# A change to a kernel

A Trainium2 kernel in raw Bass. Each change is traced through the code before it is run; then its result is given, and at the end why.

## The inputs

From the reference program:

~~~python
D_MODEL = 1024
BATCH = 1
SEQ = 512
DEPTH = 2
HEAD_DIM = 64
N_Q_HEADS = 16
N_KV_HEADS = 4
Q_PER_KV = N_Q_HEADS // N_KV_HEADS
WINDOW = 128
BLOCK = 128
ROPE_THETA = 10000.0
ATTN_Q_W = N_Q_HEADS * HEAD_DIM
ATTN_KV_W = N_KV_HEADS * HEAD_DIM
CONV_DIM = D_MODEL
CONV_WIDTH = 31
IN_COLS = ATTN_Q_W + 2 * ATTN_KV_W + 2 * CONV_DIM + 2 * D_MODEL
N_KEYS = 128
N_EXPERTS = N_KEYS * N_KEYS
N_RET_HEADS = 8
D_KEY = 256
HALF_KEY = D_KEY // 2
TOPK_HALF = 16
TOPK = 16
PEER_CHUNK = 128
EPS = 1e-6
NEG_INF = -1e30
kernel_name = "hybrid_swa_conformer_peer_adaln"
_drawn_inputs = setup_inputs
def setup_inputs(seed: int = 0) -> dict:
    key = jax.random.key(seed)
    ks = jax.random.split(key, 24)
    f32 = jnp.float32
    D = D_MODEL
    def nrm(k, shape, scale):
        return jax.random.normal(k, shape, f32) * scale
    x = jax.random.normal(ks[0], (BATCH, SEQ, D), f32)
    c = jax.random.normal(ks[1], (BATCH, D), f32)
    offset = jax.random.randint(ks[2], (BATCH, 1), 0, 1024, dtype=jnp.int32)
    positions = (jnp.arange(SEQ, dtype=jnp.int32)[None, :] + offset).astype(jnp.int32)
    return {
        "x": x,
        "c": c,
        "positions": positions,
        "ada_w": nrm(ks[3], (DEPTH, D, 6 * D), 0.5 * D ** -0.5),
        "ada_b": nrm(ks[4], (DEPTH, 6 * D), 0.01),
        "norm_mix_g": 1.0 + nrm(ks[5], (DEPTH, D), 0.05),
        "w_in": nrm(ks[6], (DEPTH, D, IN_COLS), D ** -0.5),
        "q_norm_g": 1.0 + nrm(ks[7], (DEPTH, HEAD_DIM), 0.05),
        "k_norm_g": 1.0 + nrm(ks[8], (DEPTH, HEAD_DIM), 0.05),
        "attn_sinks": nrm(ks[9], (DEPTH, N_Q_HEADS), 0.5),
        "w_o_attn": nrm(ks[10], (DEPTH, ATTN_Q_W, D), ATTN_Q_W ** -0.5),
        "conv_w": nrm(ks[11], (DEPTH, CONV_WIDTH, CONV_DIM), CONV_WIDTH ** -0.5),
        "conv_b": nrm(ks[12], (DEPTH, CONV_DIM), 0.01),
        "conv_ln_g": 1.0 + nrm(ks[13], (DEPTH, CONV_DIM), 0.05),
        "conv_ln_b": nrm(ks[14], (DEPTH, CONV_DIM), 0.01),
        "w_o_conv": nrm(ks[15], (DEPTH, CONV_DIM, D), CONV_DIM ** -0.5),
        "w_out": nrm(ks[16], (DEPTH, D, D), D ** -0.5),
        "norm_ffn_g": 1.0 + nrm(ks[17], (DEPTH, D), 0.05),
        "peer_w_query": nrm(ks[18], (DEPTH, D, N_RET_HEADS * D_KEY), D ** -0.5),
        "peer_sub_keys": nrm(ks[19], (DEPTH, N_RET_HEADS, 2, N_KEYS, HALF_KEY), HALF_KEY ** -0.5),
        "peer_u": nrm(ks[20], (DEPTH, N_EXPERTS, D), D ** -0.5),
        "peer_v": nrm(ks[21], (DEPTH, N_EXPERTS, D), 0.5),
    }
def setup_inputs(seed=0):
    import zlib
    import numpy as np
    out = dict(_drawn_inputs(seed))
    spreads = {}
    factors = {'ada_b': 3.225,
     'norm_mix_g': 3.809,
     'q_norm_g': 8.0,
     'k_norm_g': 8.0,
     'attn_sinks': 8.0,
     'conv_b': 8.0,
     'conv_ln_g': 3.986,
     'conv_ln_b': 8.0}
    for name, (base, spread) in spreads.items():
        noise = np.random.default_rng([zlib.crc32(name.encode()), seed]).standard_normal(out[name].shape)
        drawn = base * np.exp(spread * noise) if base else spread * noise
        out[name] = __import__('jax').numpy.asarray(drawn.astype(out[name].dtype))
    for name, factor in factors.items():
        out[name] = (out[name] * factor).astype(out[name].dtype)
    return out
~~~

## The kernel

This version passes the check below. Parts that the changes do not touch are left out, as marked.

~~~python
from contextlib import ExitStack
import numpy as np
import concourse.bass as bass
from concourse import mybir
F32 = mybir.dt.float32
F32R = mybir.dt.float32r
F16 = mybir.dt.float16
U32 = mybir.dt.uint32
I32 = mybir.dt.int32
ALU = mybir.AluOpType
ACT = mybir.ActivationFunctionType
AX = mybir.AxisListType.X
P = 128
DEPTH, D, T = 2, 1024, 512
C = D // P
HEAD, NKV, R = 64, 4, 4
NB = T // P
TAPS = 31
PAD = TAPS - 1
NKEYS = 128
RH, TOPK = 8, 16
EPS = 1e-6
LOWEST = -3.0e38
EARLY = 2
FIRST_GATES = 4
ND = T - P
# ... lines 27 to 30 left out
U_POOL = 4
# ... lines 32 to 39 left out
PART = NKEYS // PARTS
# ... lines 41 to 46 left out
PAIRS = ((0, 3, TOPK), (3, TOPK, 4))
CAND = sum((a1 - a0) * b for a0, a1, b in PAIRS)
# ... lines 49 to 54 stand in the diff
I_AG = 28
I_AO = I_AG + FIRST_GATES
# ... lines 57 to 60 left out
I_QRY = 68
I_U = 84
I_W = I_U + NKEYS
NT = I_W + NKEYS
NE = I_W
# ... lines 66 to 76 left out
PL = O_VB + 1
# ... lines 78 to 95 left out
def dots_by(g):
    sides, between = min(g, HALF_GROUPS) + max(0, g - (STORED + 1) * HALF_GROUPS), min(max(0, g - HALF_GROUPS), STORED * HALF_GROUPS)
    whole = 28 * HALF_GROUPS * 2 + 22 * STORED * HALF_GROUPS
    return DOTS_FIRST + (28 * sides + 22 * between) * DOTS_BY_GROUP // whole
def group_tile(g):
    return C_FIRST + g * C_TILES // GROUPS
K_ID, K_MEAN, K_BLK, K_PERM, K_IOTA, K_MASK, K_INV, K_EPS, K_EPSK, K_EPSQ = 0, 128, 256, 384, 512, 640, 896, 897, 898, 899
NCON = 900
MAGIC = 12582912.0
PI = float(np.float32(3.1415925))
TP1 = 6.28125
TP2 = float(np.float32(0.00193500518798828125))
TP3 = float(2 * np.pi - TP1 - TP2)
def constants():
    k = np.arange(P)
    con = np.zeros((P, NCON), np.float32)
# ... lines 112 to 118 left out
    con[:, K_MASK:K_MASK + 2 * P] = np.where(seen, 0.0, -1e30)
    inv = np.float32(10000.0) ** (-np.arange(0, HEAD, 2, dtype=np.float32) / np.float32(HEAD))
    con[:, K_INV] = np.where(k % HEAD < half, -1.0, 1.0) * inv[k % half]
    con[:, K_EPS] = EPS / D ** 2
    con[:, K_EPSK] = EPS
    con[:, K_EPSQ] = EPS * HEAD
    return con
def build_trunk(nc, stream, u_rows, ada, params_d, keys_d, con_d, x_d, c_d, pos_d, c_scr, g_scr, out_d):
    with ExitStack() as ctx:
        region_base = [nc.sbuf_base]
        def at(name, off_kb, shape, dt=F32):
            return nc.alloc_sbuf_tensor_at(name, shape, dt, offset=off_kb)
        def sem(name):
            return ctx.enter_context(nc.semaphore(name))
        cur = [-(-region_base[0] // 64) * 64]
        def keep(name, shape, dt=F32):
            n = 4
            for d in shape[1:]:
                n *= d
            n = n * mybir.dt.size(dt) // 4
            t = at(name, cur[0], shape, dt)
            cur[0] += -(-n // 64) * 64
            return t
        xT = keep("xT", [P, C, T])
        h_hi_base = cur[0]
# ... lines 144 to 152 stand in the diff
        lp = keep("lp", [P, PL])
        cact = keep("cact", [P, D])
        mv = keep("mv", [P, 3 * C])
        md = keep("md", [P, 6 * C])
        gs = keep("gs", [P, 2, C])
        macc = keep("macc", [P, 4])
        spare = keep("spare", [P, 32])
        st = keep("st", [P, 2, 6, R])
        rs = keep("rs", [P, 2 * NB])
# ... lines 162 to 168 stand in the diff
        sq = keep("sq", [P, 2, T])
        hx = keep("hx", [P, 2, T])
        hs = keep("hs", [P, 2, T])
        sg = keep("sg", [P, 2, T])
        ident_r = keep("ident_r", [P, P], F32R)
        numbers = keep("numbers", [P, P, 2], F16)
        cur[0] = -(-cur[0] // 64) * 64
        base = cur[0]
        KB = 1024
# ... lines 178 to 231 left out
        one_i = at("one_i", base + 74 * KB, [P, 2, GROUP // 2, P, 2], F16)
        one_j = at("one_j", base + 78 * KB, [P, 2, GROUP // 2, P, 2], F16)
        gated_hi = at("gated_hi", base + 82 * KB, [P, 2, GROUP // 2, P, 2], F16)
        gated_lo = at("gated_lo", base + 86 * KB, [P, 2, GROUP // 2, P, 2], F16)
        cg = at("cg", base + 74 * KB, [P, 4, NS + ND])
# ... lines 237 to 249 stand in the diff
        eps = con[:, K_EPS:K_EPS + 1]
        eps_k = con[:, K_EPSK:K_EPSK + 1]
        eps_q = con[:, K_EPSQ:K_EPSQ + 1]
        iota = con[:, K_IOTA:K_IOTA + P]
# ... lines 254 to 259 stand in the diff
        const_in = sem("const_in")
# ... lines 261 to 271 left out
        lay = sem("lay")
# ... lines 273 to 288 left out
        hhi_done = sem("hhi_done")
        h_ready = sem("h_ready")
# ... lines 291 to 339 left out
        c_ev = sem("c_ev")
# ... lines 341 to 343 left out
        cf_hid = sem("cf_hid")
        cf_ready = sem("cf_ready")
        out_st = sem("out_st")
        id_r = sem("id_r")
# ... lines 348 to 351 left out
        h_ev = sem("h_ev")
        ids_in = sem("ids_in")
        row_in = [sem(f"row_in{s}") for s in range(SLOTS)]
        row_used = sem("row_used")
# ... lines 356 to 359 left out
        y_tr = sem("y_tr")
# ... lines 361 to 363 left out
        def _(sp):
# ... lines 365 to 377 left out
            with sp.Fori(0, DEPTH) as l:
# ... lines 379 to 425 left out
                for u in range(U_ROUTE + 4, NKEYS + 4):
                    load(u % 4, l * NT + I_U + u)
                    for hb in range(STORED):
                        at = u - 4 - group_tile((hb + 1) * HALF_GROUPS - 1) - 1
                        for part in range(PARTS * at // STORE_TILES, PARTS * (at + 1) // STORE_TILES) if 0 <= at < STORE_TILES else ():
                            cols = slice(PART * part, PART * part + PART)
# ... lines 432 to 459 left out
        def _(pool):
            nc.gpsimd.memset(spare[:, 20:21], 0.0).then_inc(room, 1)
# ... lines 462 to 487 stand in the diff
                for n in range(SLOTS):
                    gather(n)
                for n in range(SLOTS, 2 * P):
                    pool.wait_ge(room, l * (2 * P - SLOTS) + n - SLOTS + 1)
                    pool.wait_ge(row_used, l * 2 * P + n + 1)
# ... lines 493 to 495 left out
        def _(pe):
            pe.wait_ge(rope_in, 32)
            def token_sums(b, squares, first, last):
                for tt in range(NB):
                    mm = nc.tensor.matmul(ps[:, b, 2 * tt:2 * tt + 2], squares[:, tt * P:(tt + 1) * P],
                                          mean[:, 0:2], start=first and tt == 0, stop=last and tt == NB - 1)
                return mm
            for c in range(C):
                pe.wait_ge(sqx_done, c + 1)
                mm = token_sums(0, x_squares[:, c], c == 0, c == C - 1)
            mm.then_inc(sqx_used, 1)
            with pe.Fori(0, DEPTH) as l:
                def read_no(i):
                    return l * (NE // 2) + i // 2 + 2
                def product(s, g, e, hi, lo, ready=None, chunks=None, t0=0):
                    b, n = s % 2, T - t0
                    if ready is not None:
                        pe.wait_ge(*ready)
                    pe.wait_ge(bank_read[b], e)
                    pe.wait_ge(lo_done, g + 5)
                    for c in range(C):
                        wh, wl = w_hi[:, s, c], w_lo[:, s, c]
                        if chunks is not None:
                            pe.wait_ge(chunks[0], chunks[1] + c + 1)
                        nc.tensor.matmul(ps[:, b, 0:n], wh, hi[:, c, t0:T], start=c == 0, stop=False)
                        nc.tensor.matmul(ps[:, b, 0:n], wh, lo[:, c, t0:T], start=False, stop=False)
                        mm = nc.tensor.matmul(ps[:, b, 0:n], wl, hi[:, c, t0:T], start=False, stop=c == C - 1)
                    mm.then_inc(tile_done, 1)
                def first_pair(i, hi, lo, highs, chunks):
                    for q in range(2):
                        pe.wait_ge(bank_read[q], l * (NE // 2) + i // 2 + 1)
                    pe.wait_ge(lo_done, l * NT + i + 6)
                    for c in range(C):
                        pe.wait_ge(highs[0], highs[1] + c + 1)
                        for q in range(2):
                            nc.tensor.matmul(ps[:, q], w_hi[:, (i + q) % 4, c], hi[:, c], start=c == 0, stop=False)
                            nc.tensor.matmul(ps[:, q], w_lo[:, (i + q) % 4, c], hi[:, c], start=False, stop=False)
                        pe.wait_ge(chunks[0], chunks[1] + c + 1)
                        for q in range(2):
# ... lines 535 to 540 stand in the diff
                    with pe.Fori(i0 // 4, i1 // 4) as r:
                        for s in range(4):
                            product(s, l * NT + 4 * r + s, l * (NE // 2) + 2 * r + s // 2 + 1, hi, lo,
                                    ready if s == 0 else None)
                def spread(b, k):
                    for tt in range(NB):
                        pe.wait_ge(diag_done, NB * k + tt + 1)
                        mm = nc.tensor.matmul(ps[:, b, tt * P:(tt + 1) * P], mean, rstd[:, tt * P:(tt + 1) * P],
                                              start=True, stop=True)
                    mm.then_inc(rs_wide, 1)
                spread(7, 2 * l)
                def feature_sum(k):
                    pe.wait_ge(qsq, l * 10 + k + 1)
                    if k < 2:
                        mm = nc.tensor.matmul(ps[:, 7 - 4 * k], con[:, K_BLK:K_BLK + P], sq[:, k % 2], start=True, stop=True)
                    else:
                        p, r = (k - 2) // R, (k - 2) % R
                        for n in range(NB):
                            col = 2 * NB * R * p + 2 * R * n + 2 * r
                            mm = nc.tensor.matmul(ps[:, 7 - 2 * p, col:col + 2], sq[:, k % 2, n * P:(n + 1) * P],
                                                  con[:, K_BLK:K_BLK + P:HEAD], start=True, stop=True)
                    mm.then_inc(qss, 1)
                def scores(u):
# ... lines 564 to 571 left out
                    for q in range(2):
                        for half in range(2):
                            rows64 = slice(half * HEAD, (half + 1) * HEAD)
                            mm = nc.tensor.matmul(ps[:, 2 + half, q * 256 + own(n):q * 256 + 256],
# ... lines 576 to 670 left out
                def half_scores(hp):
# ... lines 672 to 675 left out
                    pe.wait_ge(bank_read[hp % 2], read_no(I_QRY + hp))
                    for tt in range(NB):
# ... lines 678 to 702 stand in the diff
                        pe.wait_ge(c_ev, l * 2 * GROUPS + 2 * g + q + 1)
                        for t in range(4):
                            two, k = 2 * q + t // 2, t % 2
                            cols = ps[:, 2 + (2 * g + q) % 4, t * P:(t + 1) * P]
                            nc.tensor.matmul(cols, one_i[:, g % 2, two, :, k], gated_hi[:, g % 2, two, :, k],
                                             start=True, stop=False)
                            mm = nc.tensor.matmul(cols, one_i[:, g % 2, two, :, k], gated_lo[:, g % 2, two, :, k],
                                                  start=False, stop=True)
                        mm.then_inc(c_mm, 1)
                u_tiles(0, U_ROUTE)
                g = 0
                for u in range(U_ROUTE, NKEYS):
                    u_tile(u)
                    if u == U_ROUTE + 2:
                        pe.wait_ge(rt_ready, l + 1)
                        for tt in range(1, NB):
                            for k in range(3):
                                mm = nc.tensor.transpose(ps[:, 2 + tt, k * P:(k + 1) * P], routed[:, tt, k], ident)
                            mm.then_inc(rt_tr, 1)
                    while g < GROUPS and group_tile(g) == u:
# ... lines 723 to 756 stand in the diff
                    else:
                        pe.wait_ge(sqx_sum, 4 * l + 4)
                    mm = token_sums(0, x_squares[:, c], c == 0, c == 3)
                mm.then_inc(sqx_used, 1)
        @block.scalar
        def _(act):
            act.wait_ge(c_in, 16)
            nc.scalar.activation(cact[:], cact[:], ACT.Silu).then_inc(c_silu, 1)
            for k, dst in enumerate((sinT, cosT)):
# ... lines 766 to 772 stand in the diff
                nc.scalar.activation(x_squares[:, c], xT[:, c], ACT.Square).then_inc(sqx_done, 1)
# ... lines 774 to 778 left out
            for i in range(2):
                act.wait_ge(loaded[i], 16)
                nc.scalar.copy(w_hi[:, i], raw[:, i]).then_inc(hi_done, 1)
# ... lines 782 to 795 stand in the diff
                def modulated(w):
                    act.wait_ge(lay, 3 * l + w + 2)
                    for c in range(C):
                        n = (2 * l + w) * C + c
                        act.wait_ge(hx_done, n + 1)
                        if c >= 2:
                            act.wait_ge(h_ready, (2 * l + w) * C + c - 1)
# ... lines 803 to 809 stand in the diff
                def sigmoid(tile, dst, buffer_read):
                    act.wait_ge(bank_read[1], buffer_read)
                    act.wait_ge(tile_done, l * NT + tile + 5)
                    nc.scalar.activation(dst, ps[:, 0], ACT.Sigmoid).then_inc(bank_read[0], 1)
                def key_root(k):
                    act.wait_ge(qss, l * 10 + k + 1)
                    nc.scalar.activation(hs[:, k], ps[:, 7 - 4 * k], ACT.Sqrt, scale=1.0 / HEAD, bias=eps_k).then_inc(qrt, 1)
                def query_root(p):
                    act.wait_ge(qss, l * 10 + 2 + R * (p + 1))
                    cols = slice(2 * NB * R * p, 2 * NB * R * (p + 1))
                    nc.scalar.activation(rq[:, p], ps[:, 7 - 2 * p, cols], ACT.Sqrt, bias=eps_q).then_inc(rq_in, 1)
# ... lines 821 to 944 left out
                for m in range(C):
# ... lines 946 to 952 left out
                    nc.scalar.copy(o_hi[:, m], hx[:, m % 2]).then_inc(mrg_hi, 1)
                def updated_square(c):
                    act.wait_ge(bank_read[c % 2], read_no(I_OUT + c))
# ... lines 956 to 958 left out
                for i in range(I_OUT, I_QRY):
                    high_at(i + 2)
                    if i > I_OUT:
                        updated_square(i - 1 - I_OUT)
# ... lines 963 to 969 stand in the diff
                def half_scores_in(hp):
                    act.wait_ge(r_mm, l * 16 + hp + 1)
                    if hp >= 8:
                        act.wait_ge(s_read, l * 8 + hp // 2 - 3)
# ... lines 974 to 979 stand in the diff
                        half_scores_in(i - 1 - I_QRY)
# ... lines 981 to 989 stand in the diff
                    act.wait_ge(tile_done, l * NT + I_U + u + 5)
                    nc.scalar.activation(g_out[:, b], ps[:, b, 0:ND], ACT.Gelu).then_inc(bank_read[b], 1)
                    act.wait_ge(bank_read[b], read_no(I_U + u))
                    act.dma_start(g_scr[u], g_out[:, b]).then_inc(g_st[b], 16)
# ... lines 994 to 1000 stand in the diff
                    u += 1
# ... lines 1002 to 1007 left out
                while u < NKEYS:
# ... lines 1009 to 1011 left out
                    while g < GROUPS and group_tile(g) == u:
# ... lines 1013 to 1015 left out
                        for q in range(2):
# ... lines 1017 to 1023 stand in the diff
                    u += 1
                act.wait_ge(row_used, l * 2 * P + P + 4)
                nc.scalar.activation(a_sp[:], a_sp[:], ACT.Gelu).then_inc(a_gelu, 1)
                for b in range(2):
                    act.wait_ge(g_st[b], (l + 1) * (NKEYS // 2 * 16) + 16)
                nc.scalar.copy(st[:, 0, 4], st[:, 0, 3])
# ... lines 1030 to 1039 stand in the diff
                root_table()
                high_at(NT + 1)
# ... lines 1042 to 1045 left out
        def _(dve):
# ... lines 1047 to 1051 left out
            nc.vector.tensor_copy(numbers[:], iota.rearrange("k (n o) -> k n o", o=1).broadcast_to([P, P, 2])).then_inc(numbered, 1)
# ... lines 1053 to 1104 left out
            def prepare(layer_no):
# ... lines 1106 to 1111 left out
                nc.vector.scalar_tensor_tensor(out=gs[:, 0], in0=md[:, C:2 * C], scalar=1.0, in1=lp[:, 0:C],
                                               op0=ALU.add, op1=ALU.mult).then_inc(lay, 1)
            prepare(0)
            dve.wait_ge(x_in, 16)
            with dve.Fori(0, DEPTH) as l:
                def w_low(i):
                    dve.wait_ge(hi_done, l * NT + i + 1)
                    nc.vector.tensor_tensor(w_lo[:, i % 4], raw[:, i % 4], w_hi[:, i % 4].bitcast(F32),
                                            ALU.subtract).then_inc(lo_done, 1)
                def inverse_roots(k):
# ... lines 1122 to 1124 left out
                    for tt in range(NB):
                        nc.vector.tensor_scalar(rstd[:, tt * P:(tt + 1) * P], ident, rs[:, 2 * tt:2 * tt + 1], None,
                                                ALU.mult).then_inc(diag_done, 1)
                def norm(w):
# ... lines 1129 to 1136 stand in the diff
                        if c >= 2:
                            dve.wait_ge(hs_done, n * C + c - 1)
                        nc.vector.tensor_tensor(hx[:, c % 2], xT[:, c], ps[:, 7 - w], ALU.mult).then_inc(hx_done, 1)
# ... lines 1140 to 1147 left out
                def key_scale(k):
                    dve.wait_ge(qrt, l * 2 + k + 1)
                    nc.vector.reciprocal(hs[:, k], hs[:, k]).then_inc(qrs, 1)
# ... lines 1151 to 1346 left out
                for c in range(C):
# ... lines 1348 to 1352 left out
                    dve.wait_ge(tile_done, l * NT + i + 5)
                    nc.vector.scalar_tensor_tensor(out=xT[:, c], in0=ps[:, c % 2], scalar=md[:, 2 * C + c:2 * C + c + 1],
                                                   in1=xT[:, c], op0=ALU.mult, op1=ALU.add).then_inc(bank_read[c % 2], 1)
# ... lines 1356 to 1358 left out
                    if i == I_OUT + 4:
                        dve.wait_ge(mod_step, l * ADA_ALL + 5 * C + 1)
# ... lines 1361 to 1368 stand in the diff
                lows = [U_POOL]
                spent = [LOW_EVERY]
                def u_low():
# ... lines 1372 to 1379 stand in the diff
                    spent[0] += ns
# ... lines 1381 to 1387 left out
                def dot():
# ... lines 1389 to 1396 stand in the diff
                    def found(r8):
# ... lines 1398 to 1518 left out
                for tt in range(1, NB):
                    dve.wait_ge(rt_tr, l * NBD + tt)
                    cols, gate = slice(P * (tt - 1), P * tt), ps[:, 2 + tt, 2 * P:3 * P]
# ... lines 1522 to 1548 left out
                def weigh(k, r):
                    at_k = dve.snap(4 * r + k)
                    dve.wait_ge(row_in[k % 4], (l * (2 * P // SLOTS) + P // SLOTS + r + k // 4 + 1) * 16)
                    dve.wait_ge(row_used, l * 2 * P + P + 4 * r + k + 4)
                    nc.vector.scalar_tensor_tensor(out=y_sp[:], in0=gbuf[:, k % 4], scalar=a_sp[:, bass.ds(at_k, 1)],
                                                   in1=y_sp[:], op0=ALU.mult, op1=ALU.add).then_inc(row_used, 1)
                def mix(k, r):
                    dve.wait_ge(cf_ready, l * NKEYS + 4 * r + k + 3)
                    dve.wait_ge(cg_in[k % 4], (l * (NKEYS // 4) + r + k // 4) * 32 + 32)
                    j = dve.snap(4 * r + k)
                    nc.vector.tensor_tensor(coef[:, k % 2, 0:NS], cg[:, k % 4, 0:NS], cg[:, k % 4, NS:2 * NS], ALU.mult)
                    nc.vector.tensor_tensor(coef[:, k % 2, NS:].rearrange("i (b t) -> i b t", b=2), stage[:, :, bass.ds(j, 1)].rearrange("i b o t -> i (b o) t"),
# ... lines 1561 to 1572 stand in the diff
                    weigh(k, r)
                    if left >= 1:
# ... lines 1575 to 1580 left out
                dve.wait_ge(tile_done, l * NT + I_W + 4)
                nc.vector.memset(y_sp[:], 0.0).then_inc(y_zero, 1)
                dve.wait_ge(a_gelu, l + 1)
                nc.vector.tensor_tensor(a_sp[:], a_sp[:], g_sp[:], ALU.mult).then_inc(a_coef, 1)
# ... lines 1585 to 1675 left out
~~~

## The check

Each version is built for the chip and then run in the instruction-level simulator with its race detector on. The run must end, and the outputs must be finite and agree with the reference within bounds. A version can fail by a data race, a semaphore race, a deadlock, NaN or inf, wrong values, a read of memory that it has not written, or a refusal by the build. The simulator fills memory that was never written with NaN and refuses most reads of bytes that still belong to an earlier tile.

## Change 1, to the kernel above

~~~diff
--- before.py
+++ after.py
@@ -49,6 +49,8 @@
 ROW4 = PAIRS[1][0] * TOPK // 4 - PAIRS[1][0]
 DOTS_FIRST, DOTS_BY_GROUP = 4, 114
 GATE_UP = 32768.0
+W_UP, X_UP = 256.0, 16.0
+X_DOWN = 1.0 / (W_UP * X_UP)
 TOP_STEPS = RH * 45 + NB * 64 + 5
 I_K, I_V, I_Q = 2 * EARLY, 2 * EARLY + 2, 2 * EARLY + 4
 I_GLU = I_Q + C - 2 * EARLY
@@ -144,9 +146,11 @@
         h_hi = keep("h_hi", [P, C, T], F32R)
         h_lo_base = cur[0]
         h_lo = keep("h_lo", [P, C, T], F32R)
+        h16 = at("h16", h_lo_base, [P, C, 2, T], F16)
         raw_base = cur[0]
         raw = keep("raw", [P, 4, C, P])
         w_lo = at("w_lo", raw_base, [P, 4, C, P], F32R)
+        w16 = at("w16", raw_base, [P, 4, 2, C, P], F16)
         w_hi = keep("w_hi", [P, 4, C, P], F32R)
         con = keep("con", [P, NCON])
         params = keep("params", [P, DEPTH, PL])
@@ -162,7 +166,8 @@
         rq = keep("rq", [P, 2, 2 * NB * R])
         cosT = keep("cosT", [P, T])
         sinT = keep("sinT", [P, T])
-        cur[0] += 960
+        ident16 = keep("ident16", [P, P], F16)
+        cur[0] += 960 - 256
         rstd_base = cur[0]
         rstd = keep("rstd", [P, T])
         sq_base = cur[0]
@@ -237,13 +242,13 @@
         coef = at("coef", base + 84 * KB, [P, 2, ND])
         cf_hi = [at(f"cf_hi{k}", base + kb, [P, ND], F32R) for k, kb in
                  enumerate((64 * KB, 64 * KB + 1536, 87 * KB, 88 * KB + 512))]
-        cf_lo = [at("cf_lo0", rstd_base, [P, ND], F32R), at("cf_lo1", base + 67 * KB, [P, ND], F32R),
-                 at("cf_lo2", h_lo_base + 4928, [P, ND], F32R), at("cf_lo3", h_lo_base + 6464, [P, ND], F32R)]
+        cf16 = [at(f"cf16_{k}", b, [P, 2, ND], F16) for k, b in
+                enumerate((rstd_base, base + 67 * KB, h_lo_base + 4928, h_lo_base + 6464))]
         y_sp = at("y_sp", h_lo_base, [P, D])
         w_rows = [at(f"w_rows{k}", h_hi_base + 4 * KB * k, [P, D]) for k in range(4)]
         gbuf = at("gbuf", sq_base, [P, SLOTS, D])
         x_squares = at("x_squares", sq_base, [P, C, T])
-        h_tok = at("h_tok", h_lo_base, [P, C, T])
+        h_tok = at("h_tok", h_lo_base, [P, 2 * C, T // 2])
         ps = ctx.enter_context(nc.psum_tensor("ps", [P, 8, 512], F32))
         ident = con[:, K_ID:K_ID + P]
         mean = con[:, K_MEAN:K_MEAN + P]
@@ -254,6 +259,9 @@
         loaded = [sem(f"tile_loaded{s}") for s in range(4)]
         hi_done = sem("hi_done")
         lo_done = sem("lo_done")
+        w16_done = sem("w16_done")
+        h16_done = sem("h16_done")
+        x_scaled = sem("x_scaled")
         tile_done = sem("tile_done")
         bank_read = [sem(f"bank_read{b}") for b in range(2)]
         primed = sem("primed")
@@ -462,26 +470,34 @@
             nc.gpsimd.memset(spare[:, 15:20], 0.0).then_inc(lo_done, 4)
             pool.wait_ge(lo_done, 4)
             with pool.Fori(0, DEPTH) as l:
-                def low(s, g):
+                def low16(s, g):
                     high = pool.snap(g + 1)
                     pool.wait_ge(hi_done, high)
-                    nc.gpsimd.tensor_tensor(w_lo[:, s], raw[:, s], w_hi[:, s].bitcast(F32),
+                    nc.gpsimd.tensor_scalar(raw[:, s], raw[:, s], W_UP, None, ALU.mult)
+                    nc.gpsimd.tensor_tensor(w16[:, s, 0], raw[:, s], w_hi[:, s].bitcast(F32),
                                             ALU.subtract).then_inc(lo_done, 1)
                 pool.wait_ge(hhi_done, 2 * l * C + 1)
                 nc.gpsimd.tensor_tensor(spare[:, 19:20], spare[:, 17:18], spare[:, 18:19], ALU.add)
                 nc.gpsimd.memset(uT[:, :, 0:PAD], 0.0).then_inc(pad0, 1)
                 pool.wait_ge(lo_done, l * NT + I_QRY + 4)
                 nc.gpsimd.tensor_tensor(spare[:, 15:16], spare[:, 17:18], spare[:, 18:19], ALU.add)
-                with pool.Fori(I_QRY // 4, I_U // 4) as r:
+                low16(0, l * NT + I_QRY)
+                low16(1, l * NT + I_QRY + 1)
+                for c in range(C):
+                    pool.wait_ge(hhi_done, (2 * l + 1) * C + c + 1)
+                    nc.gpsimd.tensor_copy(h16[:, c, 1], h_hi[:, c].bitcast(F32)).then_inc(h16_done, 1)
+                for i in (I_QRY + 2, I_QRY + 3):
+                    low16(i % 4, l * NT + i)
+                with pool.Fori(I_QRY // 4 + 1, I_U // 4) as r:
                     for s in range(4):
-                        low(s, l * NT + 4 * r + s)
+                        low16(s, l * NT + 4 * r + s)
                 def gather(n):
                     table, ids, k = (u_rows, ids_u, n) if n < P else (v_rows, ids_v, n - P)
                     nc.gpsimd.indirect_dma_start(
                         out=gbuf[:, n % SLOTS], out_offset=None, in_=table,
                         in_offset=bass.IndirectOffsetOnAxis(ap=ids[:, k:k + 1], axis=0)).then_inc(row_in[n % SLOTS], 16)
                 for u in range(U_POOL):
-                    low(u % 4, l * NT + I_U + u)
+                    low16(u % 4, l * NT + I_U + u)
                 pool.wait_ge(ids_in, l + 1)
                 pool.wait_ge(row_used, l * 2 * P + SLOTS)
                 nc.gpsimd.tensor_tensor(spare[:, 14:15], spare[:, 17:18], spare[:, 18:19], ALU.add)
@@ -535,6 +551,40 @@
                             mm = nc.tensor.matmul(ps[:, q], w_hi[:, (i + q) % 4, c], lo[:, c], start=False, stop=c == C - 1)
                             if c == C - 1:
                                 mm.then_inc(tile_done, 1)
+                def split_done(i):
+                    return l * (NT - I_QRY) + i - I_QRY + 1
+                def product16(s, g, e, k, t0=0):
+                    b, n = s % 2, T - t0
+                    pe.wait_ge(bank_read[b], e)
+                    pe.wait_ge(hi_done, g + 1)
+                    for c in range(C):
+                        nc.tensor.matmul(ps[:, b, 0:n], w_hi[:, s, c], h_hi[:, c, t0:T], start=c == 0, stop=False)
+                    pe.wait_ge(w16_done, k)
+                    for c in range(C):
+                        nc.tensor.matmul(ps[:, b, 0:n], w16[:, s, 0, c], h16[:, c, 1, t0:T], start=False, stop=False)
+                        mm = nc.tensor.matmul(ps[:, b, 0:n], w16[:, s, 1, c], h16[:, c, 0, t0:T], start=False, stop=c == C - 1)
+                    mm.then_inc(tile_done, 1)
+                def first_queries():
+                    i = I_QRY
+                    for q in range(2):
+                        pe.wait_ge(bank_read[q], l * (NE // 2) + i // 2 + 1)
+                    pe.wait_ge(hi_done, l * NT + i + 2)
+                    for c in range(C):
+                        pe.wait_ge(hhi_done, (2 * l + 1) * C + c + 1)
+                        for q in range(2):
+                            nc.tensor.matmul(ps[:, q], w_hi[:, q, c], h_hi[:, c], start=c == 0, stop=False)
+                        if c == 0:
+                            pe.wait_ge(w16_done, split_done(i + 1))
+                        pe.wait_ge(h_ready, (2 * l + 1) * C + c + 1)
+                        for q in range(2):
+                            nc.tensor.matmul(ps[:, q], w16[:, q, 1, c], h16[:, c, 0], start=False, stop=False)
+                        pe.wait_ge(h16_done, l * C + c + 1)
+                        for q in range(2):
+                            mm = nc.tensor.matmul(ps[:, q], w16[:, q, 0, c], h16[:, c, 1], start=False, stop=c == C - 1)
+                            if c == C - 1:
+                                mm.then_inc(tile_done, 1)
+                def query(i):
+                    product16(i % 4, l * NT + i, l * (NE // 2) + i // 2 + 1, split_done(i))
                 def proj(i, hi, lo, chunks=None):
                     product(i % 4, l * NT + i, l * (NE // 2) + i // 2 + 1, hi, lo, chunks=chunks)
                 def proj_loop(i0, i1, hi, lo, ready=None):
@@ -678,25 +728,26 @@
                         mm = nc.tensor.matmul(ps[:, 2 + hp % 4, tt * P:(tt + 1) * P], qk[:, hp % 4, tt * P:(tt + 1) * P],
                                               keys[:, hp], start=True, stop=True)
                     mm.then_inc(r_mm, 1)
-                first_pair(I_QRY, h_hi, h_lo, (hhi_done, 2 * l * C + C), (h_ready, 2 * l * C + C))
+                first_queries()
                 half_scores(0)
                 for i in range(I_QRY + 2, I_U):
-                    proj(i, h_hi, h_lo)
+                    query(i)
                     half_scores(i - 1 - I_QRY)
                 half_scores(I_U - 1 - I_QRY)
                 pe.wait_ge(id_r, 1)
                 for c in range(C):
                     cols = slice((c % 4) * P, (c % 4 + 1) * P)
                     nc.tensor.matmul(ps[:, 6 + c // 4, cols], h_hi[:, c, 0:P], ident_r[:], start=True, stop=False)
-                    mm = nc.tensor.matmul(ps[:, 6 + c // 4, cols], h_lo[:, c, 0:P], ident_r[:], start=False, stop=True)
+                    mm = nc.tensor.matmul(ps[:, 6 + c // 4, cols], h16[:, c, 0, 0:P], ident16[:], start=False, stop=True)
                 mm.then_inc(h_tr, 1)
                 def u_tiles(u0, n):
                     with pe.Fori(0, n // 4) as r:
                         for s in range(4):
-                            product(s, l * NT + I_U + u0 + 4 * r + s,
-                                    l * (NE // 2) + (I_U + u0) // 2 + 2 * r + s // 2 + 1, h_hi, h_lo, t0=P)
+                            product16(s, l * NT + I_U + u0 + 4 * r + s,
+                                      l * (NE // 2) + (I_U + u0) // 2 + 2 * r + s // 2 + 1,
+                                      l * (NT - I_QRY) + I_U - I_QRY + u0 + 4 * r + s + 1, t0=P)
                 def u_tile(u):
-                    product(u % 4, l * NT + I_U + u, l * (NE // 2) + (I_U + u) // 2 + 1, h_hi, h_lo, t0=P)
+                    product16(u % 4, l * NT + I_U + u, l * (NE // 2) + (I_U + u) // 2 + 1, split_done(I_U + u), t0=P)
                 def c_group(g):
                     pe.wait_ge(lr_done, l * GROUPS + g + 1)
                     for q in range(2):
@@ -723,34 +774,41 @@
                         c_group(g)
                         g += 1
                 W_ORDER = tuple(range(2, C)) + (0, 1)
-                def experts(s, j, g, first, last):
+                def experts(s, j, g, k, first):
                     pe.wait_ge(cf_ready, j + 5)
-                    pe.wait_ge(lo_done, g + 5)
-                    for c in range(C) if last else W_ORDER:
+                    pe.wait_ge(hi_done, g + 1)
+                    for c in W_ORDER:
                         if first and c < 2:
                             pe.wait_ge(bank_read[c], (l + 1) * (NE // 2) + 1)
                         nc.tensor.matmul(ps[:, c, P:T], w_hi[:, s, c], cf_hi[s][:], start=first, stop=False)
-                        nc.tensor.matmul(ps[:, c, P:T], w_hi[:, s, c], cf_lo[s][:], start=False, stop=False)
-                        mm = nc.tensor.matmul(ps[:, c, P:T], w_lo[:, s, c], cf_hi[s][:], start=False, stop=last)
-                        if last:
-                            if c == C - 1:
-                                mm.then_inc(tile_done, 1)
-                            if c == 0:
-                                pe.wait_ge(row_used, (l + 1) * 2 * P + 4)
-                            nc.tensor.transpose(ps[:, c, 0:P], y_sp[:, c * P:(c + 1) * P], ident).then_inc(y_tr, 1)
-                    if not last:
-                        mm.then_inc(tile_done, 1)
+                    pe.wait_ge(w16_done, k)
+                    for c in W_ORDER:
+                        nc.tensor.matmul(ps[:, c, P:T], w16[:, s, 0, c], cf16[s][:, 1], start=False, stop=False)
+                        mm = nc.tensor.matmul(ps[:, c, P:T], w16[:, s, 1, c], cf16[s][:, 0], start=False, stop=False)
+                    mm.then_inc(tile_done, 1)
+                def last_experts(s, j, g, k):
+                    pe.wait_ge(cf_ready, j + 5)
+                    pe.wait_ge(w16_done, k)
+                    for c in range(C):
+                        nc.tensor.matmul(ps[:, c, P:T], w_hi[:, s, c], cf_hi[s][:], start=False, stop=False)
+                        nc.tensor.matmul(ps[:, c, P:T], w16[:, s, 0, c], cf16[s][:, 1], start=False, stop=False)
+                        mm = nc.tensor.matmul(ps[:, c, P:T], w16[:, s, 1, c], cf16[s][:, 0], start=False, stop=True)
+                        if c == C - 1:
+                            mm.then_inc(tile_done, 1)
+                        if c == 0:
+                            pe.wait_ge(row_used, (l + 1) * 2 * P + 4)
+                        nc.tensor.transpose(ps[:, c, 0:P], y_sp[:, c * P:(c + 1) * P], ident).then_inc(y_tr, 1)
                 pe.wait_ge(h_ev, 2 * l + 2)
                 pe.wait_ge(c_ev, (l + 1) * 2 * GROUPS + 4)
                 pe.wait_ge(rt_ev, (l + 1) * NBD)
                 for s in range(4):
-                    experts(s, l * NKEYS + s, l * NT + I_W + s, s == 0, False)
+                    experts(s, l * NKEYS + s, l * NT + I_W + s, split_done(I_W + s), s == 0)
                 with pe.Fori(1, NKEYS // 4 - 1) as r:
                     for s in range(4):
-                        experts(s, l * NKEYS + 4 * r + s, l * NT + I_W + 4 * r + s, False, False)
-                for s in range(4):
-                    j = NKEYS - 4 + s
-                    experts(s, l * NKEYS + j, l * NT + I_W + j, False, s == 3)
+                        experts(s, l * NKEYS + 4 * r + s, l * NT + I_W + 4 * r + s, split_done(I_W + s) + 4 * r, False)
+                for j in range(NKEYS - 4, NKEYS - 1):
+                    experts(j % 4, l * NKEYS + j, l * NT + I_W + j, split_done(I_W + j), False)
+                last_experts(3, l * NKEYS + NKEYS - 1, l * NT + NT - 1, split_done(NT - 1))
                 for c in range(4):
                     if c < 3:
                         pe.wait_ge(sqx_done, (l + 1) * C + c + 1)
@@ -766,7 +824,8 @@
                 act.wait_ge(rope_sin, 2 * k + 1)
                 nc.scalar.activation(dst[:], turn[:], ACT.Sin).then_inc(rope_sin, 1)
             act.wait_ge(rope_in, 32)
-            nc.scalar.copy(ident_r[:], ident).then_inc(id_r, 1)
+            nc.scalar.copy(ident_r[:], ident)
+            nc.scalar.mul(ident16[:], ident, X_DOWN).then_inc(id_r, 1)
             def root_table():
                 nc.scalar.activation(spare[:, 30:31], eps, ACT.Sqrt)
             def squares_of_x(c):
@@ -782,14 +841,20 @@
             with act.Fori(0, DEPTH) as l:
                 def read_no(i):
                     return l * (NE // 2) + i // 2 + 2
-                def high(s, g):
-                    nc.scalar.copy(w_hi[:, s], raw[:, s]).then_inc(hi_done, 1)
                 def high_at(i):
                     act.wait_ge(loaded[i % 4], (l * (NT // 4) + i // 4 + 1) * 16)
-                    high(i % 4, l * NT + i)
+                    if I_QRY <= i < NT:
+                        nc.scalar.mul(w_hi[:, i % 4], raw[:, i % 4], W_UP).then_inc(hi_done, 1)
+                    else:
+                        nc.scalar.copy(w_hi[:, i % 4], raw[:, i % 4]).then_inc(hi_done, 1)
                 def high_in(s, i0, r):
                     act.wait_ge(loaded[s], (l * (NT // 4) + r + i0 // 4 + 1) * 16)
-                    high(s, l * NT + i0 + 4 * r)
+                    nc.scalar.mul(w_hi[:, s], raw[:, s], W_UP).then_inc(hi_done, 1)
+                def half_word(s, g):
+                    act.wait_ge(lo_done, g + 5)
+                    nc.scalar.mul(w16[:, s, 1], w_hi[:, s].bitcast(F32), X_DOWN).then_inc(w16_done, 1)
+                def half_word_at(i):
+                    half_word(i % 4, l * NT + i)
                 def token_root(b):
                     nc.scalar.activation(rs[:], ps[:, b, 0:2 * NB], ACT.Sqrt, scale=1.0 / D ** 2,
                                          bias=eps).then_inc(rt_done, 1)
@@ -803,7 +868,10 @@
                         nc.scalar.activation(hs[:, c % 2], hx[:, c % 2], ACT.Identity, scale=gs[:, w, c:c + 1],
                                              bias=md[:, 3 * w * C + c:3 * w * C + c + 1]).then_inc(hs_done, 1)
                         act.wait_ge(hs_done, n + 1)
-                        nc.scalar.copy(h_hi[:, c], hs[:, c % 2]).then_inc(hhi_done, 1)
+                        if w == 0:
+                            nc.scalar.copy(h_hi[:, c], hs[:, c % 2]).then_inc(hhi_done, 1)
+                        else:
+                            nc.scalar.mul(h_hi[:, c], hs[:, c % 2], X_DOWN).then_inc(hhi_done, 1)
                 act.wait_ge(sqx_used, l + 1)
                 token_root(0)
                 modulated(0)
@@ -963,7 +1031,9 @@
                     if i == I_OUT + 2:
                         act.wait_ge(tile_done, l * NT + I_OUT + 4)
                         act.dma_start(keys[:], keys_d[ll]).then_inc(key_in, 16)
+                half_word_at(I_QRY)
                 updated_square(C - 1)
+                half_word_at(I_QRY + 1)
                 act.wait_ge(sq_used, l + 1)
                 token_root(7)
                 modulated(1)
@@ -974,6 +1044,8 @@
                     nc.scalar.copy(S_ring[:, hp % 8], ps[:, 2 + hp % 4].rearrange("t (b n) -> t b n", b=NB)).then_inc(r_ev, 1)
                 for i in range(I_QRY, I_U):
                     high_at(i + 2)
+                    if i > I_QRY:
+                        half_word_at(i + 1)
                     act.wait_ge(tile_done, l * NT + i + 5)
                     nc.scalar.copy(qk[:, i % 4], ps[:, i % 2]).then_inc(bank_read[i % 2], 1)
                     if i > I_QRY:
@@ -981,9 +1053,10 @@
                 half_scores_in(I_U - 1 - I_QRY)
                 act.wait_ge(h_tr, l + 1)
                 for k in range(2):
-                    nc.scalar.copy(h_tok[:, 4 * k:4 * k + 4, 0:P],
-                                   ps[:, 6 + k].rearrange("t (c d) -> t c d", c=4)).then_inc(h_ev, 1)
+                    nc.scalar.mul(h_tok[:, 8 * k:8 * k + 8, 0:P // 2],
+                                  ps[:, 6 + k].rearrange("t (c d) -> t c d", c=8), W_UP).then_inc(h_ev, 1)
                 def u_tile(u):
+                    half_word_at(I_U + u + 1)
                     high_at(I_U + u + 2)
                     b = u % 2
                     act.wait_ge(g_st[b], (l * (NKEYS // 2) + u // 2) * 16 + 16)
@@ -994,7 +1067,8 @@
                 def coef_high(s, r):
                     act.wait_ge(tile_done, l * NT + I_W + 4 * r + s + 1)
                     act.wait_ge(cg_free, l * (NKEYS + 4) + 4 * r + s + 5)
-                    nc.scalar.copy(cf_hi[s][:], coef[:, s % 2]).then_inc(cf_hid, 1)
+                    nc.scalar.mul(cf_hi[s][:], coef[:, s % 2], X_DOWN).then_inc(cf_hid, 1)
+                    nc.scalar.copy(cf16[s][:, 1], cf_hi[s][:].bitcast(F32))
                 u = 0
                 while u < EXP_TILE:
                     u_tile(u)
@@ -1017,7 +1091,7 @@
                             n, tok = 2 * g + q, (GROUP * g + 4 * q) % HALF
                             act.wait_ge(c_mm, l * 2 * GROUPS + n + 5)
                             nc.scalar.mul(stage[:, hb % 2, :, tok:tok + 4].rearrange("i j t -> i t j"),
-                                          ps[:, 2 + n % 4].rearrange("i (t j) -> i t j", t=4), 1.0 / GATE_UP).then_inc(c_ev, 1)
+                                          ps[:, 2 + n % 4].rearrange("i (t j) -> i t j", t=4), X_UP / GATE_UP).then_inc(c_ev, 1)
                         g += 1
                         if g == GROUPS:
                             nc.scalar.copy(st[:, 0, 4], st[:, 0, 3]).then_inc(cg_free, 4)
@@ -1030,10 +1104,12 @@
                 with act.Fori(0, NKEYS // 4 - 1) as r:
                     for s in range(4):
                         coef_high((s + 1) % 4, r + (s + 1) // 4)
+                        half_word((s + 1) % 4, l * NT + I_W + 4 * r + s + 1)
                         high_in((s + 2) % 4, I_W + s + 2, r)
                 for s in range(4):
                     if s < 3:
                         coef_high(s + 1, NKEYS // 4 - 1)
+                        half_word_at(NT - 4 + s + 1)
                     if s < 2:
                         high_at(I_W + NKEYS - 4 + s + 2)
                 high_at(NT)
@@ -1129,8 +1205,12 @@
                     n = 2 * l + w
                     def h_low(c):
                         dve.wait_ge(hhi_done, n * C + c + 1)
-                        nc.vector.tensor_tensor(h_lo[:, c], hs[:, c % 2], h_hi[:, c].bitcast(F32),
-                                                ALU.subtract).then_inc(h_ready, 1)
+                        if w == 0:
+                            nc.vector.tensor_tensor(h_lo[:, c], hs[:, c % 2], h_hi[:, c].bitcast(F32),
+                                                    ALU.subtract).then_inc(h_ready, 1)
+                        else:
+                            nc.vector.scalar_tensor_tensor(out=h16[:, c, 0], in0=h_hi[:, c].bitcast(F32), scalar=-1.0 / X_DOWN,
+                                                           in1=hs[:, c % 2], op0=ALU.mult, op1=ALU.add).then_inc(h_ready, 1)
                     inverse_roots(2 * l + w)
                     dve.wait_ge(rs_wide, 2 * l + w + 1)
                     for c in range(C):
@@ -1361,8 +1441,11 @@
                         nc.vector.tensor_tensor(md[:, 3 * C:5 * C], md[:, 3 * C:5 * C], lp[:, O_AB + 3 * C:O_AB + 5 * C],
                                                 ALU.add).then_inc(mod_sum, 1)
                         dve.wait_ge(mod_sum, 4 * l + 3)
+                        nc.vector.tensor_scalar(md[:, 3 * C:4 * C], md[:, 3 * C:4 * C], X_UP, None, ALU.mult)
                         nc.vector.scalar_tensor_tensor(out=gs[:, 1], in0=md[:, 4 * C:5 * C], scalar=1.0, in1=lp[:, C:2 * C],
-                                                       op0=ALU.add, op1=ALU.mult).then_inc(lay, 1)
+                                                       op0=ALU.add, op1=ALU.mult).then_inc(x_scaled, 1)
+                        dve.wait_ge(x_scaled, l + 1)
+                        nc.vector.tensor_scalar(gs[:, 1], gs[:, 1], X_UP, None, ALU.mult).then_inc(lay, 1)
                 norm(1)
                 count = [0]
                 dots = [0]
@@ -1372,8 +1455,9 @@
                     u = lows[0]
                     lows[0] += 1
                     dve.wait_ge(hi_done, l * NT + I_U + u + 1)
-                    nc.vector.tensor_tensor(w_lo[:, u % 4], raw[:, u % 4], w_hi[:, u % 4].bitcast(F32),
-                                            ALU.subtract).then_inc(lo_done, 1)
+                    nc.vector.scalar_tensor_tensor(out=w16[:, u % 4, 0], in0=raw[:, u % 4], scalar=W_UP,
+                                                   in1=w_hi[:, u % 4].bitcast(F32), op0=ALU.mult,
+                                                   op1=ALU.subtract).then_inc(lo_done, 1)
                 def mark(ins, ns=0):
                     count[0] += 1
                     ins.then_inc(top_step, 1)
@@ -1389,8 +1473,8 @@
                     n, k = dots[0], dots[0] % SLOTS
                     dots[0] += 1
                     dve.wait_ge(row_in[k], (l * (2 * P // SLOTS) + n // SLOTS + 1) * 16)
-                    row = gbuf[:, k].rearrange("t (c d) -> t c d", c=C)
-                    nc.vector.tensor_tensor_reduce(out=row, in0=row, in1=h_tok[:, :, 0:P], scale=1.0, scalar=0.0,
+                    row = gbuf[:, k].rearrange("t (c d) -> t c d", c=2 * C)
+                    nc.vector.tensor_tensor_reduce(out=row, in0=row, in1=h_tok[:, :, 0:P // 2], scale=1.0, scalar=0.0,
                                                    op0=ALU.mult, op1=ALU.add,
                                                    accum_out=a_sp[:, n:n + 1]).then_inc(row_used, 1)
                 def top16(segments, ns=0):
@@ -1561,12 +1645,13 @@
                                             cg[:, k % 4, 2 * NS:].rearrange("i (b t) -> i b t", b=2), ALU.mult).then_inc(cg_free, 1)
                 def mixed_low(k, r):
                     dve.wait_ge(cf_hid, l * NKEYS + 4 * r + k + 1)
-                    nc.vector.tensor_tensor(cf_lo[k % 4][:], coef[:, k % 2], cf_hi[k % 4][:].bitcast(F32),
-                                            ALU.subtract).then_inc(cf_ready, 1)
+                    nc.vector.scalar_tensor_tensor(out=cf16[k % 4][:, 0], in0=cf_hi[k % 4][:].bitcast(F32), scalar=-1.0 / X_DOWN,
+                                                   in1=coef[:, k % 2], op0=ALU.mult, op1=ALU.add).then_inc(cf_ready, 1)
                 def weight_low(k, r):
                     dve.wait_ge(hi_done, l * NT + I_W + 4 * r + k + 1)
-                    nc.vector.tensor_tensor(w_lo[:, k % 4], raw[:, k % 4], w_hi[:, k % 4].bitcast(F32),
-                                            ALU.subtract).then_inc(lo_done, 1)
+                    nc.vector.scalar_tensor_tensor(out=w16[:, k % 4, 0], in0=raw[:, k % 4], scalar=W_UP,
+                                                   in1=w_hi[:, k % 4].bitcast(F32), op0=ALU.mult,
+                                                   op1=ALU.subtract).then_inc(lo_done, 1)
                 def w_step(k, r, left=2):
                     if left >= 2:
                         mix(k + 2, r)
~~~

### Trace

1. The hunks, in order.
 - Constants W_UP=256, X_UP=16, X_DOWN=1/4096.
 - `h16` is laid over `h_lo`, `w16` over `raw`, and `ident16` takes 256 bytes of an old gap.
 - `cf_lo*` becomes `cf16_*`; `h_tok` becomes [P, 16, 256].
 - New semaphores `w16_done`, `h16_done`, `x_scaled`.
 - Pool: `low16` and the `h16[:, c, 1]` copies.
 - PE: `product16`, `first_queries`, new `experts` and `last_experts`.
 - ACT: scaled highs, `half_word`, scaled `h_hi`, `h_tok` and `stage`, and a second write in `coef_high`.
 - DVE: `h16[:, c, 0]`, X_UP on `md` and `gs`, new low parts, dots over 16 chunks.

2. Sizes. `h16` is 8·2·512·2 = 16384 bytes per partition, the size of `h_lo`. `w16` is 4·2·8·128·2 = 16384, the size of `raw`; slot s has 4096 bytes in both, with w16[s,0] in the first 2048 and w16[s,1] in the rest. `cf16` is 2·384·2 = 1536, as `cf_lo` was. `ident16` is 256 bytes and the gap shrinks by 256, so `rstd_base` does not move.

3. Does writing w16[s,0] over raw[s] spoil its own input? Element k is read at byte 4k and written at 2k, so the writes trail the reads in ascending order. A two-tensor instruction has no 2-port mode, as the Trainium skill says for two-input VectorE work, so the split-half order does not arise. w16[s,1] is written by `half_word` only after `lo_done`, when raw has been consumed. This closes.

4. Scaling. `hs` is 16h since `gs` and md[3C:4C] are multiplied by X_UP. `h_hi` = hs/4096 = h/256, and `w_hi` = 256w, so the product is w·h. h16[c,0] = hs − 4096·h_hi is 16 times the rest; w16[s,1] = w_hi/4096 = w/16; the product fits. w16[s,0] = 256w − w_hi meets h16[c,1] = h/256, which fits. The transpose gives h/256, and `h_tok` multiplies by 256. `stage` carries X_UP, so `coef` is 16 times and the expert terms follow the same algebra. Values agree on paper.

5. Counts of `w16_done` in layer 0. ACT gives tiles 68 and 69 before the norm, then `half_word_at(i + 1)` for i = 69..83 gives 70..84, then u_tile(0..127) gives 85..212, the loop gives I_W+1 = 213..336, and the tail 337..339. That is 272 = NT − I_QRY, so `split_done(339)` = 272 matches. At tile 70 PE waits for 3, which is the third increment.

6. Is there a cycle at the queries? Highs of 68 and 69 are issued at i = 66 and 67 of the I_OUT loop. Pool's first two `low16` follow and release both `half_word_at` calls. Pool then waits for `hhi_done`, which ACT raises in `modulated(1)` afterwards. `low16` of 70 waits for ACT's high at i = 68, and ACT asks for its low at i = 69. No cycle.

7. Is there a cycle at the expert tiles? In u_tile(127) ACT waits on `lo_done` for tile 212. DVE waits `a_gelu`, which ACT raises only after that call, before the printed a_sp product. Whether DVE issues the low of tile 212 before that wait is in left-out lines, so this remains undecided.

8. Does `h_tok` overwrite live `h16`? Each of its 16 chunks is 1024 bytes and the first 256 are written, which are tokens 0..127 of one h16 half. The u tiles use t0=P and read tokens 128..511 only; the query tiles and the transposes precede `h_tr`. Closed.

9. Are the bytes of cf16_2 and cf16_3, inside `h_lo`, free at their first write? ACT's own gelu of tile 127 followed `tile_done`, and it waits `row_used` past the 128 dots. Later trips wait `tile_done` I_W+4r+s+1, which covers tile j−4 of the same slot. Closed. Does PE see cf16[s][:, 1]? The copy precedes that slot's printed `half_word` for s+1 on ACT, and `experts` waits for `w16_done` before reading it. Closed for the printed trips.

10. Same-engine dependences. DVE's in-place `gs` scaling is preceded by `dve.wait_ge(x_scaled, l + 1)`, and md and gs are disjoint, so that one is fenced. In `modulated`, ACT writes hs, then `act.wait_ge(hs_done, n + 1)`, then reads it: the kernel fences ACT against itself. `weigh` likewise waits on `row_used` for y_sp.

11. Now `coef_high`:
`nc.scalar.mul(cf_hi[s][:], coef[:, s % 2], X_DOWN).then_inc(cf_hid, 1)`
`nc.scalar.copy(cf16[s][:, 1], cf_hi[s][:].bitcast(F32))`
The second reads the 384 words that the first writes, and nothing stands between them. For s=1, r=0 the increment takes `cf_hid` up, yet only DVE's `mixed_low` waits on it. Does ACT's queue order close this? The ScalarE queue is FIFO for issue, but the Trainium skill's VectorE page reports a ScalarE accumulator output read stale by the next op as its scale, with no semaphore. FIFO issue is thus not completion, and the read is unordered. It recurs on every trip: 128 per layer.

12. `low16` has the same shape on Pool: `tensor_scalar(raw[:, s], raw[:, s], W_UP, ...)` carries no increment and the next `tensor_tensor` reads raw[:, s]. Each Q7 core works on its own 16 partitions, and the skill's warning concerns partitions of a different core, so this pair is less certain. It would be met earlier, at tile 68.

13. Weighing. Numbers, counts, aliases and PE waits agree. The `a_gelu` cycle is possible but rests on unseen lines. The unfenced ACT write and read of `cf_hi` are on every schedule, against the kernel's own habit, with the Pool pair as a second candidate. The forecast is a data race reported by the detector.

Verdict before the run: it fails with a data race (chance of passing: 23 in 100).

### Result

The version failed with a data race.

~~~text
RaceCondition: Single-core race (core 0)
READ(raw_53) without proper synchronization with prior op WRITE(raw_53) which is Pool instruction #11, but this READ is only synchronized with Pool instructions through #9.
Prior Instruction I-3662 :  PL TensorScalarPtr wait:S[hi_done]>=R[Pool_tmp_3659] out=[dt.float32@raw_53_set:[[4096, 128], [1, 1024]]] in=[dt.float32@raw_53_set:[[4096, 128], [1, 1024]], 256] op0=AluOpType.mult reverse0=False op1=AluOpType.bypass reverse1=False apply_transpose=False is_tensor_scalar_addr=False is_scalar_tensor_tensor=False is_tensor_tensor_scan=False negate_second_output=False 
Current Instruction I-3663 :  PL TensorTensor out=[dt.float16@w16_55_set:[[8192, 128], [1, 1024]]] in=[dt.float32@raw_53_set:[[4096, 128], [1, 1024]], dt.float32@w_hi_56_set:[[4096, 128], [1, 1024]]] op=AluOpType.subtract  update:S[lo_done]++1
~~~

## Trying a fix

Step 12 found this fault: Pool I-3662, #11, is the `tensor_scalar` writing `raw`; I-3663 is the `tensor_tensor` reading it, ordered only through #9. A counted wait must stand between them. Step 11's ACT pair needs mending too: computing both outputs from `coef` removes its dependence, and moving `cf_hid` to the second covers both reads and writes.

~~~diff
--- before.py
+++ after.py
@@ -263,4 +263,5 @@
         h16_done = sem("h16_done")
         x_scaled = sem("x_scaled")
+        raw_scaled = sem("raw_scaled")
         tile_done = sem("tile_done")
         bank_read = [sem(f"bank_read{b}") for b in range(2)]
@@ -471,8 +472,9 @@
             pool.wait_ge(lo_done, 4)
             with pool.Fori(0, DEPTH) as l:
-                def low16(s, g):
-                    high = pool.snap(g + 1)
+                def low16(s, i):
+                    high = pool.snap(l * NT + i + 1)
                     pool.wait_ge(hi_done, high)
-                    nc.gpsimd.tensor_scalar(raw[:, s], raw[:, s], W_UP, None, ALU.mult)
+                    nc.gpsimd.tensor_scalar(raw[:, s], raw[:, s], W_UP, None, ALU.mult).then_inc(raw_scaled, 1)
+                    pool.wait_ge(raw_scaled, l * (I_U + U_POOL - I_QRY) + i - I_QRY + 1)
                     nc.gpsimd.tensor_tensor(w16[:, s, 0], raw[:, s], w_hi[:, s].bitcast(F32),
                                             ALU.subtract).then_inc(lo_done, 1)
@@ -482,14 +484,14 @@
                 pool.wait_ge(lo_done, l * NT + I_QRY + 4)
                 nc.gpsimd.tensor_tensor(spare[:, 15:16], spare[:, 17:18], spare[:, 18:19], ALU.add)
-                low16(0, l * NT + I_QRY)
-                low16(1, l * NT + I_QRY + 1)
+                low16(0, I_QRY)
+                low16(1, I_QRY + 1)
                 for c in range(C):
                     pool.wait_ge(hhi_done, (2 * l + 1) * C + c + 1)
                     nc.gpsimd.tensor_copy(h16[:, c, 1], h_hi[:, c].bitcast(F32)).then_inc(h16_done, 1)
                 for i in (I_QRY + 2, I_QRY + 3):
-                    low16(i % 4, l * NT + i)
+                    low16(i % 4, i)
                 with pool.Fori(I_QRY // 4 + 1, I_U // 4) as r:
                     for s in range(4):
-                        low16(s, l * NT + 4 * r + s)
+                        low16(s, 4 * r + s)
                 def gather(n):
                     table, ids, k = (u_rows, ids_u, n) if n < P else (v_rows, ids_v, n - P)
@@ -498,5 +500,5 @@
                         in_offset=bass.IndirectOffsetOnAxis(ap=ids[:, k:k + 1], axis=0)).then_inc(row_in[n % SLOTS], 16)
                 for u in range(U_POOL):
-                    low16(u % 4, l * NT + I_U + u)
+                    low16(u % 4, I_U + u)
                 pool.wait_ge(ids_in, l + 1)
                 pool.wait_ge(row_used, l * 2 * P + SLOTS)
@@ -1068,6 +1070,6 @@
                     act.wait_ge(tile_done, l * NT + I_W + 4 * r + s + 1)
                     act.wait_ge(cg_free, l * (NKEYS + 4) + 4 * r + s + 5)
-                    nc.scalar.mul(cf_hi[s][:], coef[:, s % 2], X_DOWN).then_inc(cf_hid, 1)
-                    nc.scalar.copy(cf16[s][:, 1], cf_hi[s][:].bitcast(F32))
+                    nc.scalar.mul(cf_hi[s][:], coef[:, s % 2], X_DOWN)
+                    nc.scalar.mul(cf16[s][:, 1], coef[:, s % 2], X_DOWN).then_inc(cf_hid, 1)
                 u = 0
                 while u < EXP_TILE:
~~~

Pool scales 16 query and 4 U tiles per layer, so `raw_scaled` reaches 20 per layer and each wait counts its own scaling. On ACT both products read only `coef`; `cf_hid` keeps its count and, through `mixed_low`, orders both before PE and before `coef` is reused. The risks are one more semaphore, a slightly different half-word rounding, and step 7's possible `a_gelu` deadlock, which rests on unseen lines. The balance favours a pass. Chance of passing: 77 in 100.

The patched version passed the check.

The run confirms that the patched version passes; it was not run on a chip. The patch cures the Pool fault by waiting for the scaling's own completion, and keeps the whole change. It gives up any overlap of Pool's two instructions. No run tested the ACT hunk alone, so it is not proven needed. Moving `cf_hid` also puts both ACT products before `mixed_low`, and through `cf_ready` before PE.

## Why change 1 failed

The deciding rule comes from the message: Pool's program order is not taken as completion of its earlier write. Before the change `low` had one instruction, which read `raw` after `hi_done`, with no Pool producer.

Harm on a chip is unclear: the Trainium skill's GPSIMD page measured stale reads across different Q7 cores. Here both operands start at the same partition, so each core reads its own share. Not run.

The trace in hindsight. The forecast was right, but step 13 put another pair first: the reported one is step 12's, named there as "less certain" and in step 13 as "a second candidate". The message shows it is certain for the checker.

Step 3 rests `low16` on "two-input VectorE work"; that instruction runs on GpSimd, so the ground given is for the wrong engine.

Step 9 closes PE's read of `cf16[s][:, 1]` "for the printed trips". The first trip of slot 0 stays open there, because its `coef_high` call is in left-out lines and may come after `half_word_at(I_W)`. The patched version orders it through `cf_hid` and `cf_ready`.

Step 11's ACT pair is likely a second race, which no run reported. The patched version lacks it.

Step 7 rested on left-out lines. The passing run settles that doubt, and step 4's values, in the simulator for the patched version.

To carry over. When an instruction reads what an earlier compute instruction of the same engine wrote, look between them for an explicit drain or a wait on an increment of the writer, or of a later compute instruction of that engine, directly or through another engine that waited for it; this checker does not accept Pool program order in its place.
